# A change to a kernel

A Trainium2 kernel in Tile. Each change is traced through the code before it is run; then its result is given, and at the end why.

## The inputs

From the reference program:

~~~python
D_MODEL = 1024
BATCH = 1
SEQ = 256
DEPTH = 1
N_HEADS = 8
QK_NOPE_DIM = 64
QK_ROPE_DIM = 32
V_HEAD_DIM = 64
Q_LORA_RANK = 384
KV_LORA_RANK = 256
ROPE_BASE = 10000.0
Q_BLOCK = 128
QK_DIM = QK_NOPE_DIM + QK_ROPE_DIM
ATTN_WIDTH = N_HEADS * V_HEAD_DIM
CONV_CHANNELS = 512
CONV_KERNEL = 31
N_GROUPS = 4
EXPERTS_PER_GROUP = 8
TOP_K_IN_GROUP = 2
D_EXPERT = 128
EPS = 1e-6
SPLIT_POINTS = tuple(int(v) for v in np.cumsum([Q_LORA_RANK, KV_LORA_RANK, QK_ROPE_DIM, 2 * CONV_CHANNELS]))
IN_COLS = Q_LORA_RANK + KV_LORA_RANK + QK_ROPE_DIM + 2 * CONV_CHANNELS + 2 * D_MODEL
DEPTH_2 = 2
CHUNK = 64
N_MIXERS = 2
GDN_QK_HEADS = 8
GDN_V_HEADS = 16
GDN_HEAD_DIM = 128
GDN_QK_WIDTH = GDN_QK_HEADS * GDN_HEAD_DIM
GDN_V_WIDTH = GDN_V_HEADS * GDN_HEAD_DIM
GDN_CONV_CH = 2 * GDN_QK_WIDTH + GDN_V_WIDTH
GDN_IN_WIDTH = GDN_CONV_CH + GDN_V_WIDTH + 2 * GDN_V_HEADS
CONV_WIDTH = 4
FOX_HEADS = 16
FOX_HEAD_DIM = 64
FOX_WIDTH = FOX_HEADS * FOX_HEAD_DIM
def setup_inputs(seed=0):
    out = dict(first_inputs(seed))
    for name, value in second_inputs(seed + 1).items():
        if name != "x":
            out[name + "_2"] = value
    return out
def setup_inputs(seed=0):
    import zlib
    import numpy as np
    out = dict(_drawn_inputs(seed))
    spreads = {}
    factors = {'ada_b': 3.096,
     'norm1_g': 8.0,
     'norm2_g': 5.966,
     'q_norm_g': 8.0,
     'kv_norm_g': 8.0,
     'conv_b': 8.0,
     'conv_ln_g': 8.0,
     'conv_ln_b': 8.0,
     'router_group_b': 8.0,
     'router_expert_b': 8.0,
     'final_norm_g': 2.706,
     'ada_b_2': 3.192,
     'a_norm_w_2': 3.118,
     'b_qn_w_2': 8.0,
     'b_kn_w_2': 8.0,
     'b_f_bias_2': 27.64}
    for name, (base, spread) in spreads.items():
        noise = np.random.default_rng([zlib.crc32(name.encode()), seed]).standard_normal(out[name].shape)
        drawn = base * np.exp(spread * noise) if base else spread * noise
        out[name] = __import__('jax').numpy.asarray(drawn.astype(out[name].dtype))
    for name, factor in factors.items():
        out[name] = (out[name] * factor).astype(out[name].dtype)
    return out
~~~

## The kernel

This version passes the check below. Parts that the changes do not touch are left out, as marked.

~~~python
import math
from contextlib import ExitStack
from types import SimpleNamespace
import numpy as np
import concourse.bacc as bacc
import concourse.bass as bass
import concourse.tile as tile
from concourse import mybir
from concourse.bass_utils import run_bass_kernel_spmd
F = mybir.dt.float32
R = mybir.dt.float32r
B16 = mybir.dt.bfloat16
# ... lines 13 to 15 left out
AX = mybir.AxisListType
PSUM = bass.MemoryType.PSUM
ET = mybir.EngineType
MANUAL = {ET.PE, ET.DVE, ET.Activation, ET.SP, ET.Pool}
# ... lines 20 to 22 left out
def bcast(ap2d, parts):
    return bass.AP(tensor=ap2d.tensor, offset=ap2d.offset, ap=[[0, parts]] + [list(p) for p in ap2d.ap])
# ... lines 25 to 32 left out
class Feed:
    def __init__(self):
        self.q, self.late, self.sides, self.hook = [], [], [], None
        self.ahead, self.due, self.hold, self.far = 4, 0.0, None, False
# ... lines 37 to 39 left out
    def later(self, fn, us=0.0):
        self.late.append([us, fn])
    def chain(self, *steps):
        def go(i):
            def fn():
                steps[i][1]()
                if i + 1 < len(steps):
                    go(i + 1)
            self.later(fn, steps[i][0])
        go(0)
# ... lines 50 to 59 left out
    def drain(self):
        while self.late:
            self.late.pop(0)[1]()
# ... lines 63 to 66 left out
    def _step(self):
# ... lines 68 to 89 left out
        while any(s[2] >= 1 for s in self.sides):
            for s in [s for s in self.sides if s[2] >= 1]:
                s[2] -= 1
                if next(s[0], self) is self:
# ... lines 94 to 97 left out
    def run(self, us):
        self.due += us
        while self.due > 0 and self.q and self.q[0] is not self.hold:
            self.due -= self._step()
        self.due = min(self.due, 0.0)
# ... lines 103 to 109 stand in the diff
    def finish(self, j=None):
        while self.q and (j is None or j in self.q):
            self._step()
        if not self.q:
            self.drain()
            for s in list(self.sides):
                self.exhaust(s[0])
class Kern:
    def __init__(self, tc, ctx, inp, out, taps=None):
        self.tc, self.nc, self.ctx, self.inp, self.out, self.taps = tc, tc.nc, ctx, inp, out, taps
        self.const = ctx.enter_context(tc.tile_pool(name="const", bufs=1))
# ... lines 121 to 126 stand in the diff
    def tap(self, name, ap, rearr=None):
        if self.taps is None or name not in self.taps:
            return
        shape = list(ap.shape)
# ... lines 131 to 134 left out
    def pmm(self):
        return self.ps.tile([128, 512], F, name="mm", bufs=3)
    def ptp(self):
        return self.ps.tile([128, 512], F, name="tp", bufs=5)
    def constants(self):
# ... lines 140 to 143 left out
        self.ident = c.tile([128, 128], F, name="ident")
        nc.vector.tensor_scalar(self.ident, jp, 0.0, None, op0=OP.is_equal)
# ... lines 146 to 169 left out
        self.sel = c.tile([128, 1], F, name="sel")
        nc.vector.tensor_scalar(self.sel, p32f, 0.0, None, op0=OP.is_equal)
    def vec_columns(self, rows_list, name):
        return self.vec_turn(self.vec_load(rows_list), name)
# ... lines 174 to 180 stand in the diff
            o += r.shape[0]
        return raw
    def vec_turn(self, raw, name):
        nc = self.nc
        n = raw.shape[0]
        p = self.ptp()
        nc.tensor.transpose(p[:, :n], raw, self.ident[:n, :n])
        t = self.const.tile([128, n], F, name=name)
        nc.scalar.activation(t, p[:, :n], AF.Copy)
        return t
    def wdma(self, w2d, k0, kn, n0, n):
        raw = self.wp.tile([128, 2048], F, name="raw", bufs=self.NR)
        v = raw[:, :kn * n].rearrange("p (k n) -> p k n", k=kn)
# ... lines 194 to 203 left out
    def wpieces(self, w2d, ka, kb, n0, n, hl=None):
# ... lines 205 to 321 left out
    def gemm_parts(self, h, ko, w2d, n0, evac, parts, hl=None):
# ... lines 323 to 346 left out
    def gemm_feat_g(self, h, ko, w2d, n0, n, evac):
# ... lines 348 to 351 left out
        def body():
# ... lines 353 to 355 left out
            for bp in range(n // 256):
                p = self.pmm().rearrange("p (b t) -> p b t", b=2)
                for b in range(2):
                    c0 = bp * 256 + b * 128
# ... lines 360 to 384 left out
    def ada_load(self, w2d, ci, early=False, tiles=None):
        wv = w2d.rearrange("(p j) n -> p j n", j=8)
        out = []
        for hf in range(2):
            if tiles:
                raw = tiles[hf]
            elif early and hf:
                raw = self.wp.tile([128, 2048], F, name="rawh", tag="hl", bufs=self.NH)
            else:
                raw = self.wp.tile([128, 2048], F, name="raw", bufs=self.NR)
            v = raw.rearrange("p (j n) -> p j n", j=4)
            self.nc.sync.dma_start(v, wv[:, hf * 4:hf * 4 + 4, ci * 512:(ci + 1) * 512])
            out.append(v)
        return out
    def ada_mul(self, crep, raws, psum=None):
        nc = self.nc
        p = (psum or self.pmm)()
        for hf in range(2):
# ... lines 403 to 409 stand in the diff
        return self.ada_mul(crep, self.ada_load(w2d, ci, early))
    def ada_g(self, crep, w2d, r0, ci, out, hf, strided=None, tiles=None):
        st = {}
        def load():
            st["raws"] = self.ada_load(w2d, ci, tiles=tiles)
# ... lines 415 to 445 stand in the diff
        if n <= 4:
            nc.gpsimd.tensor_scalar(r, ssq, scale, EPS, op0=OP.mult, op1=OP.add)
            nc.gpsimd.tensor_tensor(r, r, self.pexp.to_broadcast([128, n]), OP.pow)
        else:
            x = self.sm.tile([128, n], F, name=f"rstdx{n}")
            nc.vector.tensor_scalar(x, ssq, scale, EPS, op0=OP.mult, op1=OP.add)
            self.rsqrt(r, x, self.sm.tile([128, n], F, name=f"rstdt{n}"))
# ... lines 453 to 472 left out
        self.nc.vector.reduce_sum(t, ss, axis=AX.X)
# ... lines 474 to 486 left out
    def to_feat(self, xn, ko, pool, name, a, b=None, keep=False, tags=None, **kw):
# ... lines 488 to 491 left out
        hf = pool.tile([128, ko, 256], F, name=name + "_f", **kws(2)) if keep else None
# ... lines 493 to 504 left out
    def feat_e(self, items, hi, lo, hf, a, b):
        nc = self.nc
        last = None
        def parts(sl, f):
            if hf is not None:
                nc.scalar.activation(hi[:, sl, :], f, AF.Copy)
            elif self.manual:
                nc.scalar.activation(hi[:, sl, :], f, AF.Copy)
            else:
                nc.vector.tensor_copy(hi[:, sl, :], f)
            nc.vector.tensor_sub(lo[:, sl, :], f, hi[:, sl, :].bitcast(F))
# ... lines 516 to 552 left out
        parts = {}
# ... lines 554 to 627 left out
    def block1a(self):
        nc, tc, inp, feed = self.nc, self.tc, self.inp, self.feed
        const = self.const
        with tc.tile_pool(name="p1", bufs=1) as pool, tc.manual_schedule(engines=MANUAL):
            def U(name, tag, *shape, dt=F):
                return pool.tile([128] + list(shape), dt, name=name, tag=tag, bufs=1)
# ... lines 634 to 647 left out
            def latent(dst, ss, n):
                def ev(t, p):
                    sq = pool.tile([128, 512], F, name="lsq", tag="A2", bufs=3)[:, :n]
# ... lines 651 to 660 left out
            pa = [self.ada_mul(crep, raws[0])]
            raws.append(self.ada_load(aw, 1, tiles=ga))
            raws.append(self.ada_load(aw, 3))
            b1, a1, sc1 = [const.tile([128, 8], F, name=n) for n in ("b1", "a1", "sc1")]
            xn = pool.tile([128, 2, 1024], F, name="xn", tag="XQ", bufs=1)
            ssq = self.sm.tile([128, 2], F, name="ssq")
            for t in range(2):
                nc.scalar.activation(xn[:, t, :], x[:, t, :], AF.Square, accum_out=ssq[:, t:t + 1])
            self.scaled(x, self.rstd(ssq, 1.0 / 1024, 2), xn)
            self.adab = self.vec_turn(braw, "adab")
            g1 = self.adab[:, 96:104]
            feed.q = [gq[0], gk[0]]
            for hf in range(2):
                sl = slice(4 * hf, 4 * hf + 4)
# ... lines 675 to 688 stand in the diff
                    feed.side(self.rope_tables(pool, pos), 5.0)
                    feed.finish(gq[0])
                    for g in (gq, gk):
                        g[1].todo = g[1].load()
                    vraw = self.vec_load([
# ... lines 694 to 701 left out
                        inp["final_norm_g"].rearrange("(r c) -> r c", c=128),
                        inp["final_norm_w_2"].rearrange("(r c) -> r c", c=128),
# ... lines 704 to 707 left out
    def block1_rest(self, pool, U, x, h, crep, ql, kvl, qss, kss, gq, gk, vraw, craw):
        nc, inp, const, feed, ident = self.nc, self.inp, self.const, self.feed, self.ident
# ... lines 710 to 732 left out
        cols = {n: const.tile([128, 8], F, name=n) for n in ("gt1", "b2", "b2s", "sc2", "sc2s", "gt2")}
# ... lines 734 to 736 left out
        def gate(i):
# ... lines 738 to 740 left out
        def ada(i):
            n, ci, st = (("gt1", 4, None), ("b2", 6, "b2s"), ("sc2", 8, "sc2s"), ("gt2", 10, None))[i // 2]
            return self.ada_g(crep, aw, 0, ci + i % 2, cols[n], i % 2, (cols[st], bst[st]) if st else None)
        self.m2 = [[const.tile([128, 8], F, name=f"mod2{i}{j}") for j in range(3)] for i in range(2)]
        adas = [ada(i) for i in range(8)] + [self.ada2(0, j) for j in range(4)]
        done = set()
        def latent_done(dst):
# ... lines 748 to 752 left out
            def scale():
                nc.scalar.activation(xn[:, 0, :], dst[:, 0, :n], AF.Copy, scale=r[0][:, 0:1])
                nc.vector.tensor_scalar(xn[:, 1, :], dst[:, 1, :n], r[0][:, 1:2], None, op0=OP.mult)
            def turn():
                items.extend((k0, min(2, ko - k0), self.feat_t(xn, k0, min(2, ko - k0))) for k0 in range(0, ko, 2))
            def parts():
                self.feat_e(items, *t_, None, self.vec[:, g0:g0 + ko], None)
                out.extend(t_)
# ... lines 761 to 767 left out
        cb, lng, lnb = vec[:, 13:17], vec[:, 17:21], vec[:, 21:25]
        self.nw2 = [vec[:, 25:33], vec[:, 33:41]]
        self.anw = vec[:, 41:42]
        self.gfin, self.gfin2 = vec[:, 42:50], vec[:, 50:58]
# ... lines 772 to 776 left out
        for n, c0 in (("b2s", 3072), ("sc2s", 4096)):
# ... lines 778 to 795 left out
        cv = pool.tile([128, 4, 256], F, name="cv")
# ... lines 797 to 810 left out
        feed.side(conv, self.CONV_RATE)
        feed.finish(guq[0])
        v = U("v", "T3", 2, 8, 64)
        feed.finish(guq[1])
        feed.side(rope(qv[:, :, :, 64:96], qv[:, :, :, 64:96], 8), 2.0)
        for i in range(8):
            last = gate(i)
            feed.add(last, adas[2 + i])
        feed.finish(ga1)
        self.block2_setup()
        self.tap("q", q)
        self.tap("k", k)
# ... lines 823 to 830 stand in the diff
            nc.vector.tensor_tensor(of.rearrange("p t (h d) -> p t h d", h=4), po,
                                    rs[:, :, :, None].to_broadcast([128, 2, 4, 64]), OP.mult)
            def turn():
                p = self.ptp().rearrange("p (k t) -> p k t", k=2)
                for b in range(2):
                    for t in range(2):
                        nc.tensor.transpose(p[:, b, t * 128:(t + 1) * 128], of[:, t, 128 * b:128 * b + 128], ident)
                sl = slice(2 * i, 2 * i + 2)
# ... lines 839 to 845 stand in the diff
        yh = U("yh", "H0", 8, 256, dt=R)
        yl = U("yl", "H1", 8, 256, dt=R)
        uh = U("u_hi", "T4", 4, 256, dt=R)
        ul = U("u_lo", "T5", 4, 256, dt=R)
        def wo(i):
            def ev(bp, p):
                sl = slice(4 * i + 2 * bp, 4 * i + 2 * bp + 2)
                nc.vector.tensor_mul(gates[0][:, sl, :], p, gates[0][:, sl, :])
            return self.gemm_feat_g((ah, al), 4, inp["w_o_attn"][0], 512 * i, 512, ev)
        def wc(i):
            def ev(bp, p):
                s0 = 4 * i + 2 * bp
                sl = slice(s0, s0 + 2)
                t2 = pool.tile([128, 2, 256], F, name="yt", tag="A2", bufs=3)
                nc.vector.tensor_mul(t2, p, gates[1][:, sl, :])
                nc.vector.tensor_add(t2, gates[0][:, sl, :], t2)
# ... lines 862 to 868 stand in the diff
                sl = slice(256 * i, 256 * i + 256)
                for t in range(2):
                    yt = pool.tile([128, 256], F, name="yg", tag="A2", bufs=3)
                    nc.vector.tensor_mul(yt, p[:, t, :], gt1[:, sl])
# ... lines 873 to 896 stand in the diff
                nc.tensor.matmul(pv_[:, t:t + 1], sq[:, b, t * 128:(t + 1) * 128], self.ones[:, 0:1],
                                 start=b == 0, stop=b == 3)
        var = pool.tile([128, 2], F, name="cvar")
        nc.vector.tensor_copy(var, pv_[:, 0:2])
        rc = self.rstd(var, 1.0 / 512, 2)
        feed.run(2.4)
        rs = self.ptp()[:, :256]
        for t in range(2):
            nc.tensor.matmul(rs[:, t * 128:(t + 1) * 128], rc[:, t:t + 1].to_broadcast([128, 128]), ident,
# ... lines 906 to 917 stand in the diff
        nc, ident = self.nc, self.ident
        st = [{} for _ in range(n)]
        rs = pool.tile([128, n // 4, 2, 4], F, name="rsum")
        nks = [128 * full, 256]
        pairs = [(kt, t) for kt in range(2) for t in range(2) if 128 * kt < nks[t]]
        def turn(hd):
            if need:
                need(hd)
            qk = pool.tile([kd, 2, 256], F, name="qkT", bufs=3)
            p = self.ptp()[:kd, :].rearrange("p (a t) -> p a t", a=2)
            for t in range(2):
                for a, src in enumerate(qk_of(t, hd)):
                    nc.tensor.transpose(p[:, a, t * 128:(t + 1) * 128], src, ident)
            turned(hd, qk, p)
            st[hd]["qk"] = qk
        def score(hd):
            qk = st[hd]["qk"]
            s = self.ptp().rearrange("p (t k) -> p t k", t=2)
            for t in range(2):
                m, c0 = mask(t)
                nc.tensor.matmul(s[:, t, :nks[t]], qk[:, 0, t * 128:(t + 1) * 128], qk[:, 1, :nks[t]],
                                 start=True, stop=False)
                nc.tensor.matmul(s[:, t, c0:c0 + m.shape[-1]], self.identb, m, start=False, stop=True)
            nb = self.sm.tile([128, 2], F, name="snb", bufs=6)
            P = st[hd]["P"] = pool.tile([128, 2, 256], F, name="P", bufs=3)
            if nks[0] == 256:
                nc.vector.reduce_max(nb, s, axis=AX.X)
            else:
                for t in range(2):
                    nc.vector.reduce_max(nb[:, t:t + 1], s[:, t, :nks[t]], axis=AX.X)
            nc.vector.tensor_scalar(nb, nb, -scale, None, op0=OP.mult)
            for t in range(2):
                nc.scalar.activation(P[:, t, :nks[t]], s[:, t, :nks[t]], AF.Exp, scale=scale, bias=nb[:, t:t + 1],
                                     accum_out=rs[:, hd // 4, t, hd % 4:hd % 4 + 1])
        def pturn(hd):
            P = st[hd]["P"]
            pt = self.ptp().rearrange("p (k q) -> p k q", k=2)
# ... lines 955 to 963 stand in the diff
            if j == 0:
                st[hd]["po"] = self.ptp().rearrange("p (t h d) -> p t h d", t=2, h=4)
            po, PT = st[4 * i]["po"], st[hd]["PT"]
            for t in range(2):
                kts = range(nks[t] // 128)
                for kt in kts:
                    nc.tensor.matmul(po[:, t, j], PT[:, kt, t * 128:(t + 1) * 128], v_of(kt, hd),
# ... lines 971 to 973 left out
        self.staged(n, (turn, score, pturn, weigh), step)
    def staged(self, n, stages, us):
        m = len(stages)
        for r in range(n + m - 1):
            for j in range(m):
                if 0 <= r - j < n:
# ... lines 980 to 986 stand in the diff
        pg = self.ptp()[:, :256]
        for k in range(8):
            for s in range(nt):
                nc.tensor.matmul(pg[32 * s:32 * s + 32, :], xs[:, k, c0 + 32 * s:c0 + 32 * s + 32],
                                 gu[s][:, :, k * 128:(k + 1) * 128], start=k == 0, stop=k == 7)
        sg = pool.tile([128, 128], F, name="esg", bufs=2)
        nc.scalar.activation(sg[:M], pg[:M, 0:128], AF.Silu)
# ... lines 994 to 996 left out
    def ffn2(self, pool, nt, hid, dn):
        nc = self.nc
        M = 32 * nt
        pt = self.ptp()
        nc.tensor.transpose(pt[:, :M], hid[:M, :], self.ident[:M, :M])
# ... lines 1002 to 1027 left out
    def one_hots(self, pool, iota, c0, n, slot, wk, x=""):
        nc = self.nc
        w, bufs = (n, 1) if x else (256, 2)
# ... lines 1031 to 1052 left out
    def gather(self, xh, pf, c0, n, xs):
        nc = self.nc
        for j in range(8):
# ... lines 1056 to 1061 left out
            nc.scalar.activation(xs[:, j, :n], p, AF.Identity, scale=self.a2s[:, j:j + 1],
                                 bias=self.b2s[:, j:j + 1])
# ... lines 1064 to 1069 left out
        r = pool.tile([128, 2], F, name="dr" + tag)
# ... lines 1071 to 1079 left out
        nc, inp = self.nc, self.inp
# ... lines 1081 to 1093 left out
        nc, inp, c = self.nc, self.inp, self.const
# ... lines 1095 to 1102 left out
    def moe(self, x):
        nc, tc, inp, feed = self.nc, self.tc, self.inp, self.feed
        with tc.tile_pool(name="p2", bufs=1, reuse_waits="tile") as pool:
# ... lines 1106 to 1108 left out
            gate = inp["expert_w_gate"].rearrange("l g e (p j) f -> (l g e) p (j f)", j=8)
# ... lines 1110 to 1148 left out
            m2 = self.mod2
            a2 = T("a2", 8)
            self.a2s = T("a2s", 8)
            b2, self.b2s = m2["b2"], m2["b2s"]
            nc.vector.scalar_tensor_tensor(a2, m2["sc2"], 1.0, self.g2, op0=OP.add, op1=OP.mult)
            nc.vector.scalar_tensor_tensor(self.a2s, m2["sc2s"], 1.0, self.g2s, op0=OP.add, op1=OP.mult)
            with tc.manual_schedule(engines={ET.PE}):
# ... lines 1156 to 1159 left out
                for k0 in range(0, 8, 2):
                    p = self.feat_t(xn, k0)
                    for k in range(2):
                        kk = k0 + k
                        if k == 0:
                            nc.scalar.activation(h2[:, kk, :], p[:, k, :], AF.Identity, scale=a2[:, kk:kk + 1],
                                                 bias=b2[:, kk:kk + 1])
# ... lines 1167 to 1173 stand in the diff
                        nc.tensor.matmul(p, h2[:, k, t * 128:(t + 1) * 128], self.rw[:, k, :],
                                         start=k == 0, stop=k == 7)
                    nc.vector.tensor_add(lg[:, t, :], p, self.rb)
                self.tap("lg", lg)
                nc.scalar.activation(xh[0], xn, AF.Copy)
                def first_max(src, m, n, name):
                    eq = T(name + "q", 2, n)
                    nc.vector.tensor_tensor(eq, src, m[:, :, None].to_broadcast([128, 2, n]), OP.is_equal)
                    rv = rev[:, None, 0:n].to_broadcast([128, 2, n])
                    nc.vector.tensor_mul(eq, eq, rv)
                    mr = T(name + "r", 2)
                    nc.vector.reduce_max(mr, eq, axis=AX.X)
                    oh = T(name, 2, n)
                    nc.vector.tensor_tensor(oh, rv, mr[:, :, None].to_broadcast([128, 2, n]), OP.is_equal)
# ... lines 1188 to 1227 left out
                w2 = T("w2", 2)
# ... lines 1229 to 1238 left out
                ci = T("ci", 32, dt=I32)
# ... lines 1240 to 1294 left out
            with tc.manual_schedule(engines={ET.PE}):
# ... lines 1296 to 1300 left out
                def prep(i):
# ... lines 1302 to 1307 left out
                    if q % 2 == 0:
                        n = 256 if q < 8 else 64
                        c0 = 128 * q
# ... lines 1311 to 1315 left out
                    s["PT"] = pool.tile([128, 256], R, name="PTs", bufs=4)
                    self.slot_side(pool, hot[q - q % 2][0], 128 * (q % 2), m, s["PT"], wslot[:, q:q + 1])
# ... lines 1318 to 1325 left out
                def s3(i):
                    q = order[i]
                    s = st[q]
                    self.ffn3(s["nt"], s["y"], acc, i == 0, i == 8, s["PT"])
                self.staged(9, (prep, s1, s2, s3), 0)
        return acc
# ... lines 1332 to 1338 stand in the diff
        order = [(t, n) for n in range(2) for t in range(2)]
        for t, n in order:
            sl = slice(512 * n, 512 * n + 512)
            nc.vector.tensor_add(x[:, t, sl], acc[t][n], x[:, t, sl])
            eng = nc.gpsimd if n == 0 else nc.vector
            eng.tensor_tensor(xg[:, t, sl], x[:, t, sl], gf[:, sl], OP.mult)
            nc.scalar.activation(junk[:, 0, sl], x[:, t, sl], AF.Square, accum_out=ss[:, 0, t, n:n + 1])
        if mid:
            mid()
        for t, n in order:
            sl = slice(512 * n, 512 * n + 512)
            nc.scalar.activation(junk[:, 1, sl], xg[:, t, sl], AF.Square, accum_out=ss[:, 1, t, n:n + 1])
        if mid:
            mid()
        sq = self.sm.tile([128, 2, 2], F, name="jsq", bufs=1)
        nc.vector.tensor_add(sq, ss[:, :, :, 0], ss[:, :, :, 1])
# ... lines 1355 to 1410 left out
        inp = self.inp
# ... lines 1412 to 1425 left out
        raw = self.vec_load([inp["a_conv_w_2"][0].rearrange("t (b c) -> (t b) c", c=128)])
# ... lines 1427 to 1430 left out
    def layer_a(self, acc, x):
        tc = self.tc
        with tc.tile_pool(name="p3", bufs=1, reuse_waits="tile") as pool, \
                tc.tile_pool(name="p3d", bufs=1, space=bass.MemoryType.DRAM) as dram, \
# ... lines 1435 to 1437 left out
    def gdn(self, pool, dram, acc, x):
        nc, inp, feed, ident = self.nc, self.inp, self.feed, self.ident
        def U(name, tag, *shape, dt=F):
            return pool.tile([128] + list(shape), dt, name=name, tag=tag, bufs=1)
# ... lines 1442 to 1451 left out
        def conv(p, blk, dst, then=None):
# ... lines 1453 to 1461 left out
            def silu():
                for c, d in enumerate(dst):
                    nc.scalar.activation(d, acc[:, :, c * 128:(c + 1) * 128], AF.Silu)
                if then:
                    feed.later(then, 1.2)
# ... lines 1467 to 1476 left out
        def v_g(i):
            vt = []
            def turn():
# ... lines 1480 to 1486 left out
            def ev(bp, p):
                vt.append(pool.tile([128, 2, 2, 128], F, name="vt", bufs=2))
# ... lines 1489 to 1513 left out
        hf = U("h3_f", "P2", 8, 256)
        pns = [None, None]
        def then(a, i):
            def fn():
                if i == 0:
                    pns[a] = self.ptp()[:, :16]
# ... lines 1520 to 1527 left out
        nc.vector.tensor_scalar(trigt, self.neglow, 1.0 / NEG, None, op0=OP.mult)
        def mid():
            if len(feed.q) > 4:
# ... lines 1531 to 1536 stand in the diff
        feed.finish(gq[0])
        pba = self.ptp()
        for t in range(2):
            for k in range(8):
                nc.tensor.matmul(pba[:, 32 * t:32 * t + 32], hf[:, k, t * 128:(t + 1) * 128], self.wba[:, k, :],
# ... lines 1542 to 1544 left out
        def strengths():
            nc.vector.tensor_copy(ba, pba[:, 0:64].rearrange("p (t n) -> p t n", t=2))
            nc.vector.tensor_add(xa.rearrange("p (t n) -> p t n", t=2), ba[:, :, 16:32],
                                 self.dtb[:, None, :].to_broadcast([128, 2, 16]))
            nc.scalar.activation(beta, ba[:, :, 0:16], AF.Exp, scale=-1.0)
# ... lines 1550 to 1567 left out
        gf = g.rearrange("p t n -> p (t n)")
# ... lines 1569 to 1682 left out
        parts = []
# ... lines 1684 to 1750 left out
        gate = []
        out = self.out_proj((Tiles(oh), Tiles(ol)), 16, inp["a_w_out_2"][0], gate, x)
        def gated(hg):
            hs = slice(4 * hg, 4 * hg + 4)
            r = self.sm.tile([128, 2, 4], F, name="ossq")
            def norm(c, o):
                sq = self.sm.tile([128, 4, 128], F, name="osq", tag="hft", bufs=2)
# ... lines 1758 to 1765 left out
            def scale(c, o):
# ... lines 1767 to 1773 left out
            def turn(k0):
# ... lines 1775 to 1785 left out
        def delta(hg, step):
# ... lines 1787 to 1797 left out
            def two(fn):
# ... lines 1799 to 1807 left out
            norm, scale, turn = gated(hg)
# ... lines 1809 to 1820 left out
            feed.run(step)
            pw = four(lambda j: (Uf[g_][:, 1, h0 + j, :], R2[:, j, :]))
            nc.scalar.activation(W1, pw, AF.Copy)
            feed.run(step)
# ... lines 1825 to 1827 left out
            scale(0, o0)
            feed.later(lambda: scale(1, o1), 3.0)
            feed.later(lambda: turn(0), 4.5)
            feed.later(lambda: turn(2), 5.0)
        feed.add(*gv[4:7], gz[4], gz[5], gv[7], gz[6], gz[7], *out)
        for hg in range(4):
            while 2 * hg + 1 not in vdone:
                feed.run(0.1)
# ... lines 1836 to 1842 stand in the diff
        self.fx.gate = [self.ada2(1, j, [U(f"adb{t}", t, 2048) for t in tags])
                        for j, tags in ((5, ("X0", "V")), (4, ("H0", "H1")))]
        for i in (1, 3):
            feed.finish(out[i])
            j = self.fx.gate[i // 2]
            j.todo = j.load()
        feed.finish(out[-1])
        feed.drain()
# ... lines 1851 to 1853 left out
    def fox_jobs(self):
        nc, feed = self.nc, self.feed
        win = self.inp["b_w_in_2"][0]
        fx = self.fx = SimpleNamespace(h=[])
        def silu(p, sl, tl, n, then=None, wait=0.4):
            e = fx.pool.tile([128, 2, 256], F, name="ze", bufs=2)[:, :n]
            nc.scalar.activation(e, p, AF.Exp, scale=-1.0)
            def steps():
                nc.vector.tensor_scalar(e, e, 1.0, None, op0=OP.add)
                for t in range(n):
                    for c in (slice(0, 128), slice(128, 256)):
                        yield
                        nc.vector.reciprocal(e[:, t, c], e[:, t, c])
                yield
                nc.vector.tensor_tensor(fx.z[:, tl, sl], p, e, OP.mult)
                yield
                if then:
                    then()
            feed.later(lambda: feed.side(steps(), self.ZRATE), wait)
        def zg(i):
            sl = slice(256 * i, 256 * i + 256)
            def wide(t, p):
                zr = fx.z[:, t, None, sl]
                nc.scalar.activation(zr, p[:, None, 0:256], AF.Copy)
                silu(zr, sl, slice(t, t + 1), 1, wait=10.0)
# ... lines 1879 to 1884 left out
        def qk(i, a):
            hs = slice(4 * i, 4 * i + 4)
            def ev(p):
                sq = self.sm.tile([128, 2, 256], F, name="hft", bufs=2)
# ... lines 1889 to 1906 left out
        fx.chunks = [[qk(i, 0), qk(i, 1), vg(i)] for i in range(4)]
        fx.zs = [zg(i) for i in range(4)]
        return [fx.chunks[0][0], fx.zs[3]] + fx.chunks[0][1:]
    def layer_b(self, x):
        tc = self.tc
        with tc.tile_pool(name="p4", bufs=1, reuse_waits="tile") as pool, \
                tc.manual_schedule(engines=MANUAL):
            self.fox(pool, x)
    def fox(self, pool, x):
        nc, inp, feed, ident, fx = self.nc, self.inp, self.feed, self.ident, self.fx
        def T(name, *shape, dt=F):
            return pool.tile([128] + list(shape), dt, name=name)
        fx.pool, fx.done = pool, set()
        h = [pool.tile([128, 8, 256], R, name="h4" + n, tag="h" + n, bufs=1) for n in "hl"]
        v = fx.v = T("v", 2, 1024)
        fx.z = T("z4", 2, 1024)
        qa, ka = fx.qa, fx.ka = [pool.tile([128, 2, 16, 66], F, name=n, tag=n, bufs=1) for n in ("qa", "ka")]
# ... lines 1924 to 1929 stand in the diff
        nc.gpsimd.memset(ka[:, :, :, 64:65], 1.0)
        for j in fx.gate:
            feed.q.insert(0, j)
            feed.finish(j)
        self.feat(xn, 0, 8, *h, None, *self.mod_scale(1))
        fx.h += h
        for c in self.ORDER:
            feed.add(*(fx.chunks[int(c)] if c.isdigit() else [fx.zs["abc".index(c)]]))
        feed.finish(fx.zs[3])
# ... lines 1939 to 1943 left out
        feed.finish(fx.chunks[0][2])
# ... lines 1945 to 1973 left out
        fx.ready = ready
# ... lines 1975 to 1988 left out
        def proj(i, parts, hl=None):
# ... lines 1990 to 2000 left out
        def final(t):
# ... lines 2002 to 2004 left out
            for c, eng in ((slice(0, 512), nc.vector), (slice(512, 1024), nc.scalar)):
                o = xg[0][:, t, c]
                if eng is nc.vector:
                    eng.tensor_scalar(o, o, r, None, op0=OP.mult)
                else:
                    eng.activation(o, o, AF.Copy, scale=r)
# ... lines 2011 to 2017 left out
        feed.hold = out[0]
        self.attend(pool, 16, 66, lambda t, hd: (qa[:, t, hd, :], ka[:, t, hd, :]), turned,
                    lambda t: (self.causb, 128 * t), 1, 1.0, lambda kt, hd: v[:, kt, 64 * hd:64 * hd + 64],
                    group, self.ATT2_STEP, need)
        feed.ahead, feed.far = 6, True
# ... lines 2023 to 2033 stand in the diff
    def __init__(self, tiles):
        self.tiles = tiles
    def __getitem__(self, ix):
        p, k, t = ix
        return self.tiles[k // 4][p, k % 4, t]
def build(tc, inp, out, taps=None, stop=None):
    with ExitStack() as ctx:
        kern = Kern(tc, ctx, inp, out, taps)
# ... lines 2042 to 2045 left out
        if stop == "1":
            with tc.tile_pool(name="pj", bufs=1) as pool:
# ... lines 2048 to 2067 left out
~~~

## The check

Each version is built for the chip and then run in the instruction-level simulator with its race detector on. The run must end, and the outputs must be finite and agree with the reference within bounds. A version can fail by a data race, a semaphore race, a deadlock, NaN or inf, wrong values, a read of memory that it has not written, or a refusal by the build. The simulator fills memory that was never written with NaN and refuses most reads of bytes that still belong to an earlier tile. Tile gives a tile its slot at its first write; tiles of one tag take their slots in the order in which the code first writes them, while other ready work may be reordered; a deadlock over slots is found when the kernel is built.

## Change 1, to the kernel above

~~~diff
--- before.py
+++ after.py
@@ -103,7 +103,7 @@
     def until(self, cond):
         while not cond():
             self.run(0.1)
-            if not self.q or self.q[0] is self.hold:
+            if not cond() and (not self.q or self.q[0] is self.hold):
                 for s in list(self.sides):
                     self.exhaust(s[0])
                 self.drain()
@@ -121,6 +121,7 @@
         self.wp = ctx.enter_context(tc.tile_pool(name="weights", bufs=1))
         self.sm = ctx.enter_context(tc.tile_pool(name="small", bufs=2))
         self.res = ctx.enter_context(tc.tile_pool(name="resid", bufs=1))
+        self.dr = ctx.enter_context(tc.tile_pool(name="rows", bufs=4, space=bass.MemoryType.DRAM))
         self.ps = ctx.enter_context(tc.tile_pool(name="psum", bufs=1, space=PSUM))
         self.NR, self.NH = 4, 4
         self.feed = Feed()
@@ -174,7 +175,7 @@
     def vec_load(self, rows_list):
         nc = self.nc
         n = sum(r.shape[0] for r in rows_list)
-        raw = self.sm.tile([n, 128], F, name="vecraw", bufs=4)
+        raw = self.sm.tile([n, 128], F, name="vecraw", bufs=2)
         o = 0
         for r in rows_list:
             nc.sync.dma_start(raw[o:o + r.shape[0], :], r)
@@ -403,7 +404,7 @@
             for g in range(4):
                 nc.tensor.matmul(p[32 * g:32 * g + 32, :], crep[:, hf * 4 + g, :], raws[hf][:, g, :],
                                  start=hf == 0, stop=hf == 1)
-        part = self.sm.tile([128, 512], F, name="part", bufs=2)
+        part = self.sm.tile([128, 512], F, name="part", bufs=1)
         nc.scalar.activation(part, p, AF.Copy)
         return part
     def ada_part(self, crep, w2d, ci, early=False):
@@ -415,31 +416,51 @@
             return []
         def body():
             part = self.ada_mul(crep, st["raws"], self.ptp if tiles else None)
-            self.feed.later(lambda: self.ada_fin(part, r0, ci, out, hf, strided), 3.0)
+            read, fin = self.ada_send(part, r0, ci, out, hf, strided)
+            self.feed.chain((6.0, read), (9.0, fin))
             yield 1.9
         return Job(load, body, split=False)
-    def ada_fin(self, part, r0, ci, out, hf, strided=None):
+    def ada_fin(self, part, ci, out, hf):
         nc = self.nc
         p = self.pmm()
         for j in range(4):
             nc.tensor.matmul(p[:, j:j + 1], part[:, j * 128:(j + 1) * 128], self.sel,
                              start=True, stop=True)
+        nc.vector.tensor_add(out[:, 4 * hf:4 * hf + 4], p[:, :4], self.adab[:, 4 * ci:4 * ci + 4])
+    def ada_send(self, part, r0, ci, out, hf, strided):
+        nc = self.nc
+        d = self.dr.tile([4, 512], F, name="part")
+        nc.scalar.dma_start(d, part[0:128:32, :])
+        sl = slice(64 * hf, 64 * hf + 64)
         b0 = 4 * (r0 + ci)
-        nc.vector.tensor_add(out[:, 4 * hf:4 * hf + 4], p[:, :4], self.adab[:, b0:b0 + 4])
-        if strided is not None:
-            sl = slice(64 * hf, 64 * hf + 64)
-            for j in range(8):
-                nc.tensor.matmul(p[sl, 8 + j:9 + j], part[:, j::8], self.sel, start=True, stop=True)
-            nc.vector.tensor_add(strided[0][sl, :], p[sl, 8:16], strided[1][sl, :])
-    def row(self, cols, out):
-        nc = self.nc
-        for hf in range(2):
-            p = self.ptp()
-            for j in range(4):
-                nc.tensor.matmul(p[:, j * 128:(j + 1) * 128],
-                                 cols[:, 4 * hf + j:4 * hf + j + 1].to_broadcast([128, 128]), self.ident,
-                                 start=True, stop=True)
-            nc.scalar.activation(out[:, hf * 512:(hf + 1) * 512], p, AF.Copy)
+        ts = []
+        def read():
+            ts.append(self.sm.tile([16, 128], F, name="finr", bufs=2))
+            nc.scalar.dma_start(ts[0], d.rearrange("g (j c) -> (g j) c", j=4))
+            if strided:
+                ts.append(self.sm.tile([128, 4, 8], F, name="fins", bufs=2))
+                nc.scalar.dma_start(ts[1][sl], d.rearrange("g (p j) -> p g j", j=8))
+        def fin():
+            p = self.pmm()[:, :16]
+            nc.tensor.transpose(p, ts[0], self.ident[:16, :16])
+            o = out[:, 4 * hf:4 * hf + 4]
+            nc.vector.reduce_sum(o, p.rearrange("p (g j) -> p j g", g=4), axis=AX.X)
+            nc.vector.tensor_add(o, o, self.adab[:, b0:b0 + 4])
+            if strided:
+                nc.vector.reduce_sum(strided[0][sl, :], ts[1][sl].rearrange("p g j -> p j g"), axis=AX.X)
+                nc.vector.tensor_add(strided[0][sl, :], strided[0][sl, :], strided[1][sl, :])
+        return read, fin
+    def row_put(self, cols):
+        nc = self.nc
+        p = self.ptp()[:8, :128]
+        nc.tensor.transpose(p, cols, self.ident)
+        r = self.sm.tile([8, 128], F, name="rowp", bufs=1)
+        nc.vector.tensor_copy(r, p)
+        d = self.dr.tile([1024], F, name="row")
+        nc.scalar.dma_start(d.rearrange("(j c) -> j c", c=128), r)
+        return d
+    def row_get(self, d, out):
+        self.nc.scalar.dma_start(out, bcast(d, 128))
     def rstd(self, ssq, scale, n):
         nc = self.nc
         r = self.sm.tile([128, n], F, name=f"rstd{n}")
@@ -675,14 +696,14 @@
                 if hf:
                     pa = [self.ada_mul(crep, raws[2])]
                 xt = [(k0, 2, self.feat_t(xn, k0)) for k0 in (4 * hf, 4 * hf + 2)]
-                self.ada_fin(pa[0], 0, hf, b1, hf)
+                self.ada_fin(pa[0], hf, b1, hf)
                 pa.append(self.ada_mul(crep, raws[1 + 2 * hf]))
                 if hf:
                     feed.run(1.2)
                     gq[1].prepare()
                 else:
                     gq[0].prepare()
-                self.ada_fin(pa[1], 0, 2 + hf, sc1, hf)
+                self.ada_fin(pa[1], 2 + hf, sc1, hf)
                 nc.vector.scalar_tensor_tensor(a1[:, sl], sc1[:, sl], 1.0, g1[:, sl], op0=OP.add, op1=OP.mult)
                 self.feat_e(xt, h[0], h[1], None, a1, b1)
                 if hf == 0:
@@ -823,8 +844,7 @@
         ah = U("ah", "T1", 4, 256, dt=R)
         al = U("al", "T2", 4, 256, dt=R)
         def turned(hd, qk, p):
-            nc.scalar.activation(qk[:, 0, :], p[:, 0, :], AF.Copy)
-            nc.vector.tensor_copy(qk[:, 1, :], p[:, 1, :])
+            nc.scalar.activation(qk, p, AF.Copy)
         def group(i, po, rs):
             of = pool.tile([128, 2, 256], F, name="of1", tag="A2", bufs=3)
             nc.vector.reciprocal(rs, rs)
@@ -839,7 +859,7 @@
                 nc.scalar.activation(ah[:, sl, :], p, AF.Copy)
                 nc.vector.tensor_sub(al[:, sl, :], p, ah[:, sl, :].bitcast(F))
                 done.add(i)
-            feed.later(turn, 1.0)
+            feed.later(turn, 4.0)
         self.attend(pool, 8, 96, lambda t, hd: (qv[:, t, hd, :], k[:, t, hd, :]), turned,
                     lambda t: (self.maskb[:, t, :], 0), 2, 96.0 ** -0.5, lambda kt, hd: v[:, kt, hd, :],
                     group, self.ATT1_STEP)
@@ -862,7 +882,7 @@
                 nc.scalar.activation(yh[:, sl, :], t2, AF.Copy)
                 nc.vector.tensor_sub(yl[:, sl, :], t2, yh[:, sl, :].bitcast(F))
             return self.gemm_feat_g((uh, ul), 4, inp["w_conv_out"][0], 512 * i, 512, ev)
-        gt1 = U("gt1r", "T0", 1024)
+        gt1, rowd = U("gt1r", "T0", 1024), []
         self.ssq4 = const.tile([128, 2, 4], F, name="ssq4")
         def w2(i):
             def ev(p):
@@ -873,24 +893,24 @@
                     nc.vector.tensor_add(x[:, t, sl], x[:, t, sl], yt)
                     nc.scalar.activation(yt, x[:, t, sl], AF.Square, accum_out=self.ssq4[:, t, i:i + 1])
             return self.gemm_tok_g((yh, yl), 8, inp["w_out"][0], 256 * i, 256, ev)
-        two = [wo(0), adas[10], wo(1), adas[11], wc(0), wc(1)] + [w2(i) for i in range(4)]
+        two = [wo(0), wo(1), wc(0), wc(1), adas[10], adas[11]] + [w2(i) for i in range(4)]
         feed.hold = two[0]
         feed.add(*two)
         feed.exhaust(conv)
         pm = self.ptp()[:, :256]
         for b in range(4):
             nc.tensor.matmul(pm, self.ones, cv[:, b, :], start=b == 0, stop=b == 3)
-        mu = pool.tile([128, 256], F, name="mu")
+        mu = U("mu", "T5", 256)
         nc.scalar.activation(mu, pm, AF.Copy, scale=1.0 / 512)
         sq = U("csq", "T3", 4, 256)
+        for b in range(4):
+            nc.vector.tensor_sub(cv[:, b, :], cv[:, b, :], mu)
+            nc.scalar.activation(sq[:, b, :], cv[:, b, :], AF.Square)
         feed.until(lambda: feed.q[0] is two[0] and done == {0, 1})
         for i in range(2):
             nc.scalar.activation(gates[i], gates[i], AF.Sigmoid)
-        for b in range(4):
-            nc.vector.tensor_sub(cv[:, b, :], cv[:, b, :], mu)
-            nc.scalar.activation(sq[:, b, :], cv[:, b, :], AF.Square)
         feed.hold = None
-        feed.run(3.6)
+        feed.run(1.2)
         pv_ = self.ptp()
         for t in range(2):
             for b in range(4):
@@ -906,12 +926,17 @@
                              start=True, stop=True)
         for b in range(4):
             nc.vector.tensor_mul(cv[:, b, :], cv[:, b, :], rs)
-            nc.scalar.activation(cv[:, b, :], cv[:, b, :], AF.Silu, scale=lng[:, b:b + 1],
-                                 bias=lnb[:, b:b + 1])
-            nc.scalar.activation(uh[:, b, :], cv[:, b, :], AF.Copy)
-            nc.vector.tensor_sub(ul[:, b, :], cv[:, b, :], uh[:, b, :].bitcast(F))
-        self.row(cols["gt1"], gt1)
-        feed.finish(two[3])
+        def silu(b):
+            nc.scalar.activation(cv[:, b, :], cv[:, b, :], AF.Silu, scale=lng[:, b:b + 1], bias=lnb[:, b:b + 1])
+        def parts():
+            for b in range(4):
+                nc.scalar.activation(uh[:, b, :], cv[:, b, :], AF.Copy)
+                nc.vector.tensor_sub(ul[:, b, :], cv[:, b, :], uh[:, b, :].bitcast(F))
+        feed.later(lambda: [silu(b) for b in range(4)], 1.2)
+        feed.later(parts, 2.4)
+        feed.chain((0.0, lambda: rowd.append(self.row_put(cols["gt1"]))), (6.0, lambda: self.row_get(rowd[0], gt1)))
+        feed.finish(two[1])
+        feed.drain()
         feed.finish()
         self.tap("x1", x)
     def attend(self, pool, n, kd, qk_of, turned, mask, full, scale, v_of, group, step, need=None):
@@ -955,9 +980,11 @@
             for kt, t in pairs:
                 nc.tensor.transpose(pt[:, kt, t * 128:(t + 1) * 128], P[:, t, kt * 128:(kt + 1) * 128], ident)
             PT = pool.tile([128, 2, 256], F, name="PT", bufs=2)
-            c0 = 0 if full == 2 else 128
-            nc.scalar.activation(PT[:, 0, :], pt[:, 0, :], AF.Copy)
-            nc.vector.tensor_copy(PT[:, 1, c0:], pt[:, 1, c0:])
+            if full == 2:
+                nc.scalar.activation(PT, pt, AF.Copy)
+            else:
+                nc.scalar.activation(PT[:, 0, :], pt[:, 0, :], AF.Copy)
+                nc.vector.tensor_copy(PT[:, 1, 128:], pt[:, 1, 128:])
             st[hd]["PT"] = PT
         def weigh(hd):
             i, j = hd // 4, hd % 4
@@ -980,7 +1007,7 @@
                     stages[j](r - j)
                     self.feed.run(us)
     ATT2_STEP, ORDER = 1.3, "a1b2c3"
-    CONV_RATE, ATT1_STEP, LEAD = 2.2, 1.7, 800
+    CONV_RATE, ATT1_STEP, LEAD = 1.7, 1.6, 800
     def ffn1(self, pool, nt, xs, c0, gu, wslot):
         nc = self.nc
         M = 32 * nt
@@ -1167,7 +1194,7 @@
                         else:
                             nc.vector.tensor_scalar(h2[:, kk, :], p[:, k, :], a2[:, kk:kk + 1], b2[:, kk:kk + 1],
                                                     op0=OP.mult, op1=OP.add)
-                self.row(m2["gt2"], self.gt2)
+                self.row_get(self.row_put(m2["gt2"]), self.gt2)
                 for t in range(2):
                     p = self.ptp()[:, :36]
                     for k in range(8):
@@ -1332,7 +1359,7 @@
     def join(self, U, acc, x, mid=None):
         nc = self.nc
         gf = U("gfin", "M0", 1024)
-        self.row(self.gfin, gf)
+        nc.sync.dma_start(gf, bcast(self.inp["final_norm_g"], 128))
         ss = self.sm.tile([128, 2, 2, 2], F, name="jss", bufs=1)
         xg = U("xg", "P0", 2, 1024)
         junk = U("jjunk", "M1", 2, 1024, dt=B16)
@@ -1531,6 +1558,8 @@
                 feed.finish(feed.q[0])
             else:
                 feed.prepare()
+        gated_ = []
+        feed.later(lambda: gated_.append(self.row_put(self.m2[0][2])), 30.0)
         xn = self.join(U, acc, x, mid)
         self.feat(xn, 0, 8, h[0], h[1], hf, *self.mod_scale(0))
         kq += [U(f"kq{c}", f"P{c}", 2, 8, 128) for c in range(2)]
@@ -1836,7 +1865,7 @@
             assert feed.q
             delta(hg, self.DELTA_STEP)
         gate.append(U("gate_a", "KT", 1024))
-        self.row(self.m2[0][2], gate[0])
+        self.row_get(gated_[0], gate[0])
         feed.finish(out[0])
         feed.drain()
         feed.add(*self.fox_jobs())
@@ -1924,6 +1953,10 @@
         fx.qss = T("qss", 4, 2, 2, 4)
         oh, ol = T("oh4", 8, 256, dt=R), T("ol4", 8, 256, dt=R)
         gate, gout = T("gate_b", 1024), T("gout", 1024)
+        nc.sync.dma_start(gout, bcast(inp["final_norm_w_2"], 128))
+        def put():
+            fx.row = self.row_put(self.m2[1][2])
+        feed.later(put, 30.0)
         xf = fx.xf = T("xf", 32)
         xn = self.scaled(x, self.rstd_parts(self.ssq4, 1024), pool.tile([128, 2, 1024], F, name="xn4", tag="X", bufs=1))
         nc.gpsimd.memset(qa[:, :, :, 65:66], 1.0)
@@ -2023,11 +2056,10 @@
         feed.prime()
         gate_mul(3, nc.vector)
         feed.until(lambda: len(split) == 3)
-        self.row(self.m2[1][2], gate)
+        self.row_get(fx.row, gate)
         feed.run(100.0)
         gate_turn(3)
         feed.due, feed.hold = 0.0, None
-        self.row(self.gfin2, gout)
         xg.append(pool.tile([128, 2, 1024], F, name="xg4", tag="X", bufs=1))
         feed.finish()
 class Tiles:
~~~

### Trace

1. Hunks in order.
- `until`: the drain now also needs `not cond()`.
- New DRAM pool `rows`, bufs=4, tags "part" and "row".
- `vecraw` bufs 4 to 2; `sm` tile "part" bufs 2 to 1.
- `ada_g.body`: `ada_fin` after 3.0 becomes `ada_send` plus a chain read (6.0), fin (9.0). New tags `finr` and `fins` (bufs 2), `rowp` (bufs 1).
- `row` is replaced by `row_put` (PE transpose, DRAM) and `row_get` (broadcast DMA).
- `block1a`: `ada_fin` loses `r0`.
- `turned` and `pturn`: one ScalarE copy. Delays and rates change.
- `two` is reordered; `mu` moves to tag T5; centring moves ahead of `until`; Silu and the uh/ul split are deferred; gt1 goes through DRAM.
- moe gt2, gdn gate and fox `gate` use the new rows; join `gf` and fox `gout` are broadcast from the inputs.

2. Does `fin` give the sum that `self.sel` gave? `ada_mul` writes g = 0..3 into partitions 32g..32g+31. `sel` is `is_equal(p32f, 0)`; `p32f` is left out, and its name points to partitions 0, 32, 64, 96. `part[0:128:32, :]` takes those rows into `d[4,512]`. It is a DMA whose partition step sits in dim 0, where the Trainium skill, "DMA: Bandwidth & Descriptors", says the partition is taken from. `ts[0]` row 4g+j holds `d[g, 128j:128j+128]`. The transpose gives `p[c, 4g+j]`, and `"p (g j) -> p j g"` with a reduce over X gives `o[c,j]` = sum over g of column 128j+c. The old matmul gave the same. The bias `b0 = 4*(r0+ci)` is unchanged.

3. Strided form. `d.rearrange("g (p j) -> p g j", j=8)` has shape [64,4,8], and `ts[1][sl]` has 64 partitions. Element (p,g,j) is column 8p+j, as in `part[:, j::8]`. Only `[sl]` is written and only `[sl]` is read. With hf=1 the reduce and both inputs of the add start at partition 64. No unwritten half is touched.

4. Rows. `row_put`: `cols[128,8]` transposed is [8,128] with the full `ident`, so `d[128j+c] = cols[c,j]`, the order the old `row` produced. `bcast(d,128)` gives the source `[[0,128],[1,1024]]`; a repeating source is allowed for DMA. `gf` and `gout` broadcast the inputs that `vec_load` read for `gfin` and `gfin2`. Their shape is 1-D, as `"(r c) -> r c"` shows, so the result is [128,1024].

5. Can `part` at bufs=1 lock up in `block1a`? With hf=0, `pa[0]` is read by `ada_fin(pa[0], hf, b1, hf)` before `pa.append(self.ada_mul(...))` writes the next tile. `ada_fin(pa[1], ...)` precedes the `ada_mul` of hf=1. On PE the order for the second tile is fin matmuls, mul matmuls; the ScalarE copy then waits on readers that are already issued. In `ada_g` the only reader is the DMA issued right after the copy. Each reader is traced before the next writer.

6. `vecraw` at bufs=2. Four tiles appear: `braw`, `vraw`, `craw` and the gdn `raw`. `braw` is turned at `self.adab = self.vec_turn(braw, "adab")`, before `vraw` is loaded. If `craw` is loaded before that turn it takes slot 2 and `vraw` takes the slot of `braw`; otherwise `vraw` and `craw` take one each after the turn. At most two are live either way. The turns of `vraw`, `craw` are in left-out lines.

7. `finr` and `fins` at bufs=2: can a third read be traced before the first fin? For job A at time a, read falls at a+6 and fin at a+15, if `chain` delays count from the previous step, as `go(i+1)` does. The read of the third job falls at a+2s+6 for spacing s, so s must exceed 4.5. `feed.add(last, adas[2 + i])` puts a gate job between adas; the size of that job and `_step` are left out. A read DMA waiting on ScalarE would not by itself block fin, which uses PE and DVE only. A cycle needs fin A itself (through its `pmm` slot), or a PE or DVE instruction ahead of it, to wait on ScalarE work behind read C, which is likely if the order arises. In `two`, adas[10] and adas[11] are adjacent, but `feed.drain()` after `feed.finish(two[1])` empties `late` first, so only two are in flight. In a drain, `late.pop(0)` and appended fins can give read A, read B, read C, fin A only when three reads are pending together. At the hold, ada[9] is the last job, ada[8] one gate earlier; three pending reads again need spacing under about 3. Not shown by the printed lines.

8. `mu` on tag T5 with `ul`. `ul = U("u_lo","T5",...)` is declared first but first written in `parts`. `mu` is written before, and its last reader is the moved `tensor_sub` loop. The slot is given at first write, so the order is `mu`, then `ul`. The earlier T5 owner is left out. `sq` on T3 needs `v` released; `attend` has returned, so every `weigh` is traced. `turn` uses `of` (A2), `ah`, `al`, none of T3 or T5.

9. Are uh/ul written before `wc(0)`? `feed.finish(two[1])` stops after `wo(1)`, then `feed.drain()` runs whatever of silu, parts, `row_put`, `row_get` is still in `late`. Could earlier `feed.run(1.2)` and `feed.run(2.4)` reach `wc(0)`? They total 3.6 against 6.0 in the passing code, and two projections stand ahead. `late` holds silu before parts, with delays 1.2 and 2.4, so both timed firing and `pop(0)` keep silu first. `rs` in a `ptp` bank is read at once by the four `tensor_mul`. `done == {0,1}` guarantees `ah`, `al` before the hold is lifted.

10. Deferred fins against first readers. `cols["gt1"]` comes from adas[0], adas[1], queued before attention. b2, sc2, gt2 and adas[8..11] are finished by the drains and by `feed.finish()`, whose `drain` loops until `late` is empty, chained fins included. `gt1` is written in the drain, ahead of `w2`.

11. `self.m2[0][2]` and `gated_[0]`. `row_put` is deferred by 30.0, or earlier if a drain comes. Which `ada2(0,j)` writes the gate column, and when, is left out. `gated_[0]` is read after the whole delta loop, with many `feed.run` calls between.

12. fox. `fx.gate` jobs j=5, 4 run at `feed.finish(j)` after `feed.later(put, 30.0)`. The queue still holds the `fox_jobs`, so `finish` does not drain. Their chains end about 15 after each body, below 30. If these jobs write `m2[1][2]`, fin precedes put on time; a drain with put at the head would invert this, and none is printed in that span. `mod_scale(1)` directly after reads scale and shift; their producers are left out. `fx.row` is read after `attend`, which runs 64 × 1.3.

13. `turned`: `qk` [96,2,256] and `p` match, all 512 columns written by four transposes. `pturn` with full=2 writes all four pairs; full=1 keeps the old split. DRAM write then read of `d` goes through pool tiles, which Tile tracks. SBUF shrinks: part −2 KiB, vecraw −1 KiB, mu −1 KiB, against about 1.8 KiB added.

14. No printed line leads to a failure. Open risks, by rank: a slot deadlock on `finr` or `vecraw` (steps 6, 7), then a modulation column read before its deferred fin (steps 11, 12). The riskiest new access is `wc(0)` reading `uh`, `ul`, closed by `feed.drain()` after `feed.finish(two[1])`. The forecast is a pass.

Verdict before the run: it passes the check (chance of passing: 62 in 100).

### Result

The version passed the check.

## Why change 1 passed

A near version was refused by the build:

~~~text
ValueError: Not enough space for pool "p3" with 113.3125 kb per partition, max_allocated=0 in MemoryType.SB. There was 112.90625 kb per partition left
  Pool allocated at kernel.py:1453
  line 2090, in kernel: build(tc, aps, out)
  line 2065, in build: with ExitStack() as ctx:
~~~

From that version to this one (the hunks that bear on the fault; 11 others are left out):

~~~diff
--- before.py
+++ after.py
@@ -176,5 +176,5 @@
         nc = self.nc
         n = sum(r.shape[0] for r in rows_list)
-        raw = self.sm.tile([n, 128], F, name="vecraw", bufs=3)
+        raw = self.sm.tile([n, 128], F, name="vecraw", bufs=2)
         o = 0
         for r in rows_list:
@@ -405,5 +405,5 @@
                 nc.tensor.matmul(p[32 * g:32 * g + 32, :], crep[:, hf * 4 + g, :], raws[hf][:, g, :],
                                  start=hf == 0, stop=hf == 1)
-        part = self.sm.tile([128, 512], F, name="part", bufs=2)
+        part = self.sm.tile([128, 512], F, name="part", bufs=1)
         nc.scalar.activation(part, p, AF.Copy)
         return part
@@ -430,24 +430,25 @@
     def ada_send(self, part, r0, ci, out, hf, strided):
         nc = self.nc
-        rows = part[0:128:32, :]
-        fr = self.sm.tile([16, 128], F, name="finr")
-        for g in range(4):
-            nc.scalar.dma_start(fr[4 * g:4 * g + 4, :], rows[g:g + 1].rearrange("g (j c) -> (g j) c", j=4))
-        if strided:
-            sl = slice(64 * hf, 64 * hf + 64)
-            fs = self.sm.tile([128, 4, 8], F, name="fins", bufs=2)
-            for g in range(4):
-                nc.scalar.dma_start(fs[sl, g, :], rows[g:g + 1].rearrange("g (p j) -> (g p) j", j=8))
+        d = self.dr.tile([4, 512], F, name="part")
+        nc.scalar.dma_start(d, part[0:128:32, :])
+        sl = slice(64 * hf, 64 * hf + 64)
         b0 = 4 * (r0 + ci)
+        ts = []
+        def read():
+            ts.append(self.sm.tile([16, 128], F, name="finr", bufs=2))
+            nc.scalar.dma_start(ts[0], d.rearrange("g (j c) -> (g j) c", j=4))
+            if strided:
+                ts.append(self.sm.tile([128, 4, 8], F, name="fins", bufs=2))
+                nc.scalar.dma_start(ts[1][sl], d.rearrange("g (p j) -> p g j", j=8))
         def fin():
-            p = self.ptp()[:, :16]
-            nc.tensor.transpose(p, fr, self.ident[:16, :16])
+            p = self.pmm()[:, :16]
+            nc.tensor.transpose(p, ts[0], self.ident[:16, :16])
             o = out[:, 4 * hf:4 * hf + 4]
             nc.vector.reduce_sum(o, p.rearrange("p (g j) -> p j g", g=4), axis=AX.X)
             nc.vector.tensor_add(o, o, self.adab[:, b0:b0 + 4])
             if strided:
-                nc.vector.reduce_sum(strided[0][sl, :], fs[sl].rearrange("p g j -> p j g"), axis=AX.X)
+                nc.vector.reduce_sum(strided[0][sl, :], ts[1][sl].rearrange("p g j -> p j g"), axis=AX.X)
                 nc.vector.tensor_add(strided[0][sl, :], strided[0][sl, :], strided[1][sl, :])
-        return fin
+        return read, fin
     def row_put(self, cols):
         nc = self.nc
~~~

The tightest place is SBUF space at the opening of pool "p3". The change adds three tags to the pool `small`, which stays open for the whole kernel. Per partition, `finr` takes 2 × 512 B, `fins` 2 × 128 B and `rowp` 512 B, together 1792 B. The rule comes from the message: a pool must fit in what the open pools leave.

The near version carried these tags while keeping `name="part", bufs=2` and `name="vecraw", bufs=3`. It was refused with 113.3125 kb needed and 112.90625 kb left, short by 0.40625 kb, or 416 B.

Two lines close the gap. `name="part", bufs=1` frees 2048 B and `name="vecraw", bufs=2` frees 512 B. Together they free 2.5 KiB, which leaves about 2.09 KiB spare if "p3" keeps its size. Either cut alone would likely have sufficed (not run). The kernel before the change had the larger counts but none of the new tags.

One slot for `part` is enough because each reader is traced before the next writer: `ada_fin` in `block1a`, and `nc.scalar.dma_start(d, part[0:128:32, :])` in `ada_send`. Moving `mu` to tag T5 saves space in "p1" only. The pass is a simulator result and settles nothing about the chip.

The trace in hindsight. Step 13 held the deciding sum and step 5 showed that one `part` slot suffices, but step 14 left space unranked.

Step 13: "mu −1 KiB" does not count at the tight place. `mu` lives in "p1", closed before "p3", so the saving there is 3072 − 1792 = 1280 B.



The pass settles the slot doubts of steps 6 and 7 and the ordering doubts of steps 11 and 12. Steps 2 and 6 to 12 rested on left-out lines; step 2 guessed `p32f` from its name.

To carry over. When a change adds tags to a pool that stays open for the whole kernel, add up its net bytes per partition against the largest later pool, counting only savings in pools open at that point. For each `bufs` cut that pays for it, check that every reader is traced before the slot's next writer.
